# A change to a kernel

A Trainium2 kernel in raw Bass. Each change is traced through the code before it is run; then its result is given, and at the end why.

## The inputs

From the reference program:

~~~python
D_MODEL = 1024
BATCH = 1
SEQ = 512
DEPTH = 2
DEC_BATCH = 8
DEC_SEQ = 16
PAST_LEN = 1024
CHUNK = 64
HEAD_DIM = 64
H_RET = 6
H_SWA = 6
KV_SWA = 2
G_SWA = H_SWA // KV_SWA
H_CA = 4
MIX_WIDTH = (H_RET + H_SWA + H_CA) * HEAD_DIM
SWA_WINDOW = 128
SWA_PREV_CHUNKS = SWA_WINDOW // CHUNK
SWA_ROWS = SWA_PREV_CHUNKS * CHUNK
CA_PREV_CHUNKS = 8
CA_ROWS = CA_PREV_CHUNKS * CHUNK
REL_CLIP = 128
N_REL = 2 * REL_CLIP + 1
D_FF = 2816
CONV_W = 3
EPS = 1e-6
ROPE_BASE = 10000.0
NEG_INF = -1e30
SPLIT_HEADS = (H_RET, H_RET, H_RET, H_RET, H_SWA, KV_SWA, KV_SWA, H_CA, H_CA, H_CA)
SPLIT_SIZES = tuple(h * HEAD_DIM for h in SPLIT_HEADS)
IN_COLS = sum(SPLIT_SIZES)
kernel_name = "hybrid_streaming_encoder_step"
_drawn_inputs = setup_inputs
def setup_inputs(seed: int = 0) -> dict:
    key = jax.random.key(seed)
    ks = jax.random.split(key, 24)
    f32 = jnp.float32
    def nrm(k, shape, scale):
        return jax.random.normal(k, shape, f32) * scale
    swa_rows = min(SWA_ROWS, PAST_LEN)
    ca_rows = min(CA_ROWS, PAST_LEN)
    return {
        "x_prompt": nrm(ks[0], (BATCH, SEQ, D_MODEL), 1.0),
        "x_sample": nrm(ks[1], (DEC_BATCH, DEC_SEQ, D_MODEL), 1.0),
        "cache_swa_k": nrm(ks[2], (DEPTH, DEC_BATCH, swa_rows, KV_SWA, HEAD_DIM), 1.0),
        "cache_swa_v": nrm(ks[3], (DEPTH, DEC_BATCH, swa_rows, KV_SWA, HEAD_DIM), 1.0),
        "cache_ca_k": nrm(ks[4], (DEPTH, DEC_BATCH, ca_rows, H_CA, HEAD_DIM), 1.0),
        "cache_ca_v": nrm(ks[5], (DEPTH, DEC_BATCH, ca_rows, H_CA, HEAD_DIM), 1.0),
        "state_ret": nrm(ks[6], (DEPTH, DEC_BATCH, H_RET, HEAD_DIM, HEAD_DIM), 1.0),
        "state_ffn_conv": nrm(ks[7], (DEPTH, DEC_BATCH, CONV_W - 1, D_FF), 1.0),
        "w_in": nrm(ks[8], (DEPTH, D_MODEL, IN_COLS), D_MODEL ** -0.5),
        "w_out": nrm(ks[9], (DEPTH, MIX_WIDTH, D_MODEL), MIX_WIDTH ** -0.5),
        "attn_sinks": nrm(ks[10], (DEPTH, H_SWA), 0.5),
        "rel_bias_table": nrm(ks[11], (DEPTH, N_REL, H_CA), 0.1),
        "norm_mix": 1.0 + nrm(ks[12], (DEPTH, D_MODEL), 0.01),
        "norm_ffn": 1.0 + nrm(ks[13], (DEPTH, D_MODEL), 0.01),
        "w_gate": nrm(ks[14], (DEPTH, D_MODEL, D_FF), D_MODEL ** -0.5),
        "w_up": nrm(ks[15], (DEPTH, D_MODEL, D_FF), D_MODEL ** -0.5),
        "conv_w": nrm(ks[16], (DEPTH, CONV_W, D_FF), CONV_W ** -0.5),
        "conv_b": nrm(ks[17], (DEPTH, D_FF), 0.01),
        "w_down": nrm(ks[18], (DEPTH, D_FF, D_MODEL), D_FF ** -0.5),
        "norm_final": 1.0 + nrm(ks[19], (D_MODEL,), 0.01),
    }
def setup_inputs(seed=0):
    import zlib
    import numpy as np
    out = dict(_drawn_inputs(seed))
    spreads = {}
    factors = {'attn_sinks': 64.0,
     'rel_bias_table': 4.815,
     'norm_mix': 3.362,
     'norm_ffn': 4.892,
     'conv_b': 7.32,
     'norm_final': 32.353}
    for name, (base, spread) in spreads.items():
        noise = np.random.default_rng([zlib.crc32(name.encode()), seed]).standard_normal(out[name].shape)
        drawn = base * np.exp(spread * noise) if base else spread * noise
        out[name] = jnp.asarray(drawn.astype(out[name].dtype))
    for name, factor in factors.items():
        out[name] = (out[name] * factor).astype(out[name].dtype)
    return out
~~~

## The kernel

This version passes the check below. Parts that the changes do not touch are left out, as marked.

~~~python
import concourse.bass as bass
from concourse import mybir
from contextlib import ExitStack
F32 = mybir.dt.float32
F32R = mybir.dt.float32r
ALU = mybir.AluOpType
ACT = mybir.ActivationFunctionType
AX = mybir.AxisListType
DEPTH, D_MODEL, D_FF, HEAD_DIM = 2, 1024, 2816, 64
SEQ, STREAMS, STEP = 512, 8, 16
P = 128
PROMPT_BLOCKS = SEQ // P
BLOCKS = PROMPT_BLOCKS + 1
SAMPLE = PROMPT_BLOCKS
FRAMES = SEQ + STREAMS * STEP
# ... lines 16 to 19 left out
H_RET, H_SWA, KV_SWA, G_SWA, H_CA = 6, 6, 2, 3, 4
SWA_CACHE, CA_CACHE = 128, 512
# ... lines 22 to 26 left out
SWA_ROWS = H_SWA * STEP
# ... lines 28 to 36 left out
KEY_START = (6 * P, 10 * P, 14 * P, 0, 6 * P, 10 * P)
VALUES = GROUPS - 1
SLABS = 2
IN_UNITS = 24
RET_Q, RET_K, RET_V, RET_G, SWA_V, CA_V = 0, 3, 6, 9, 12, 13
SWA_OUT, CA_OUT, RET_OUT = 0, 3, 6
# ... lines 43 to 48 stand in the diff
FF_TILES = D_FF // P
FF_HALF = FF_TILES // FFN_HALVES
DOWN_SPLIT = (6, 5)
CONV_ROW = 2 + SEQ
CONV_STREAM = 2 + STEP
CONV_LEN = CONV_ROW + STREAMS * CONV_STREAM
CONV_OUT = CONV_LEN - 2
OUT_UNIT = IN_UNITS
FFN_UNIT = OUT_UNIT + KT
PLAIN = 3
# ... lines 59 to 86 left out
class Signal:
    def __init__(self, sem, keys):
        self.sem, self.keys = sem, list(keys)
        self.place = {k: n + 1 for n, k in enumerate(self.keys)}
        self.sent = 0
    def done(self, instruction, key):
        assert self.keys[self.sent % len(self.keys)] == key, (self.keys[self.sent % len(self.keys)], key)
        self.sent += 1
        return instruction.then_inc(self.sem, 1)
# ... lines 96 to 99 left out
    def wait(self, engine, layer, key):
        engine.wait_ge(self.sem, layer * len(self.keys) + self.place[key])
def build(nc, x_in, consts, w_in, w_out, w_gu, w_down, gains, gain_final, conv_par, sinks, sinks_rows, rel, rel_rows,
# ... lines 103 to 105 left out
    with ctx:
        def sb(name, shape, dt=F32, scope=ctx):
            return scope.enter_context(nc.sbuf_tensor(name, shape, dt))
        def sem(name):
            return ctx.enter_context(nc.semaphore(name))
        def signal(name, keys):
            return Signal(sem(name), keys)
# ... lines 113 to 129 left out
        with ExitStack() as under:
# ... lines 131 to 133 left out
            PTS = sb("PTS", [P, 1536], scope=under)
            ZS = sb("ZS", [P, STREAMS, P], scope=under)
            SWK = sb("SWK", [P, STREAMS, P], scope=under)
            SWV = sb("SWV", [P, STREAMS, P], scope=under)
        XNH = sb("XNH", [P, KT, FRAMES], F32R)
        XNL = sb("XNL", [P, KT, FRAMES], F32R)
# ... lines 140 to 171 left out
        T = sb("T", [P, BLOCKS, TOKEN_SLOTS, P])
        F = sb("F", [P, 8, FRAMES])
        SP = sb("SP", [P, PROMPT_BLOCKS, 3, P])
# ... lines 175 to 182 left out
        MS = sb("MS", [P, 5, P])
# ... lines 184 to 194 left out
        IDENT, ONES = const("ident"), const("ones")
# ... lines 196 to 232 left out
        jobs, taker = [], {}
        def job(key, engine):
            jobs.append(key)
            taker[key] = engine
# ... lines 237 to 245 left out
        def turn_jobs(unit):
# ... lines 247 to 249 left out
            if kind == "ca":
                return [("ca turn", i, h) for h in range(H_CA if i else 1)]
            if kind == "swa sample":
                return [("swas turn", a) for a in range(4)]
            return [("cas turn", i, a) for a in range(2)]
        def out_jobs(unit):
            kind, i = unit
# ... lines 257 to 262 stand in the diff
        CAS_BACK = ATT_UNITS.index(("ca sample", 3)) + 2
        SWA_SAMPLE = ATT_UNITS.index(("swa sample", 0))
        for u in ATT_UNITS[:2]:
            for k in score_jobs(u):
                job(k, "dve")
        for n in range(-1, len(ATT_UNITS)):
            for u in ATT_UNITS[n + 1:n + 2]:
                for k in turn_jobs(u):
                    job(k, "act")
# ... lines 272 to 292 stand in the diff
        RET_STEPS += [[("out", SAMPLE), ("sample state", 0)], [("sample state", 1), ("sample state", 2)], []]
        def ret_slots(b):
            return slice(RET_OUT, RET_OUT + 3) if b < SAMPLE else slice(RET_Q, RET_Q + 3)
        RET_JOBS = [k for step in RET_STEPS for k in step]
        RET_BANK = {"scores": 4, "state": 2, "out": 3}
# ... lines 298 to 310 left out
        def bank(key, width=512):
            return PSUM[:, (order[key] + FIRST_BANK) % 8, 0:width]
# ... lines 313 to 323 left out
        inverse = signal("inverse", ATT_UNITS)
# ... lines 325 to 328 left out
        ret_scaled, ret_gated = signal("ret_scaled", ["scaled"]), signal("ret_gated", ["gated"])
# ... lines 330 to 383 left out
        def block_start(b):
            return HALF_PROMPT if b == SAMPLE else P * b + 2 * HALF_SAMPLE * (b // 2)
        def block_cols(ap, b):
            return ap[:, block_start(b):block_start(b) + P]
        def mixed_cols(ap, b, first, n):
            return ap[:, first:first + n, block_start(b):block_start(b) + P]
# ... lines 390 to 447 left out
            return streams[:, a, :, 2:], GP[:, 2 + HALF_PROMPT * a:2 + HALF_PROMPT * (a + 1)]
        def conv_par_of(l, t):
            return lambda c: CONVP[:, bass.ds(l, 1), bass.ds(t, 1), c]
        def heads(ap):
# ... lines 452 to 457 stand in the diff
            return (2, 0) if i else (1, P)
        PS_ROWS = PS[0:SWA_ROWS, 0:STREAMS * (SWA_CACHE + STEP)].rearrange("p (b n) -> p b n", b=STREAMS)
        CA_WIDTH = CA_CACHE + STEP
        def sample_probs(i):
# ... lines 462 to 464 left out
        def ca_turned(i):
            return PTC if i else SPREAD[:, 512:1024]
# ... lines 467 to 469 left out
        def _(sp):
# ... lines 471 to 481 left out
            for l in range(DEPTH):
                for n in range(2 if l else 0):
                    load_unit(l, n, w_in[l, n])
                if l:
                    squares_step.wait(sp, l, ("mix", 0))
                sp.wait_ge(residual, l * RESIDUALS + KT)
                sp.dma_start(ST[:, :, :, :], ret_state[l]).then_inc(states_loaded, 16)
                for n in range(2, IN_UNITS):
                    load_unit(l, n, w_in[l, n, :, 0:unit_width(n)], width=unit_width(n))
                    if n == 10:
                        column_sums.wait(sp, l, "mix")
# ... lines 493 to 497 left out
                rotary_step.wait(sp, l, (SAMPLE, 4))
                sp.dma_start(STAB[:, :], rel_rows[l]).then_inc(rel_rows_loaded, 16)
                ret_done.wait(sp, l, ("out", SAMPLE))
                sp.dma_start(NS[:, :, :], ret_state_turned[l]).then_inc(turned_loaded, 16)
                sp.dma_start(TAB[:, :, :], rel[l]).then_inc(rel_loaded, 16)
                def load_keys(r):
                    att_done.wait(sp, l, ("cas scores", r - 1, 1))
                    for b2 in range(2):
                        sp.dma_start(CAK[:, b2, :, :], ca_kt[l, 2 * r + b2]).then_inc(cak_loaded[b2], 16)
                def load_values(r):
                    att_done.wait(sp, l, ("cas out", r - 1))
# ... lines 509 to 556 left out
        def _(pool):
# ... lines 558 to 591 left out
            nc.gpsimd.memset(MS[:, :, :], 0.0).then_inc(head_zeros, 1)
# ... lines 593 to 602 left out
            with pool.Fori(0, DEPTH) as l:
# ... lines 604 to 647 left out
                def ffn_tile(t):
# ... lines 649 to 658 left out
                    nc.gpsimd.tensor_tensor(prompt_of(YT[:, :]), prompt_of(UT[:, :]),
                                            halves(CT[:, 0:SEQ]), ALU.mult).then_inc(product_done, 1)
                    ct_streams = bass.AP(tensor=CT[:, :].tensor, offset=CT[:, CONV_ROW:].offset,
                                         ap=[CT[:, :].ap[0], [4 * CONV_STREAM, 2], [CONV_STREAM, 4], [1, STEP]])
                    nc.gpsimd.tensor_tensor(
                        sample_of(YT[:, :]).rearrange("p a (b t) -> p a b t", t=STEP),
                        sample_of(UT[:, :]).rearrange("p a (b t) -> p a b t", t=STEP),
                        ct_streams, ALU.mult).then_inc(product_done, 1)
                with pool.Fori(0, STREAMS) as b:
                    ffn_tile(2 * b)
                    for out, src in ((ca_kt_copy, ca_kt), (ca_v_copy, ca_v)):
                        pool.dma_start(out[l, b], src[l, b]).then_inc(copied, 16)
                    ffn_tile(2 * b + 1)
                for out, src in ((swa_kt_copy, swa_kt), (swa_v_copy, swa_v)):
                    pool.dma_start(out[l], src[l]).then_inc(copied, 16)
# ... lines 674 to 679 left out
            for a in range(2):
                cols = slice(HALF * a, HALF * (a + 1))
                pool.wait_ge(final_copied, len(POOL_TILES) + a + 1)
                for k in POOL_TILES:
                    nc.gpsimd.tensor_tensor(X[:, k, cols], X[:, k, cols], YT[:, cols], ALU.mult).then_inc(final_shared, 1)
# ... lines 685 to 688 left out
        def _(act):
            def hi(l, n, extra=0, width=KT * P):
# ... lines 691 to 694 left out
                nc.scalar.activation(WH[:, s, 0:width], RAW[:, s, 0:width], ACT.Copy).then_inc(hi_ready[s], 1)
            def norm(l, name):
# ... lines 697 to 700 left out
                first = {"mix": 5, "ffn": 4}[name]
# ... lines 702 to 731 left out
            def exps(l, u):
# ... lines 733 to 750 left out
                elif kind == "swa sample":
                    shift_ready.wait(act, l, (u, 0))
                    for a, k in enumerate(score_jobs(u)):
                        att_done.wait(act, l, k)
# ... lines 755 to 776 left out
            def take_turns(l, u):
                kind, i = u
                for m, k in enumerate(turn_jobs(u)):
                    att_done.wait(act, l, k)
                    if kind == "swa":
                        count, _ = swa_keys(i)
                        src = bank(k).rearrange("p (h n) -> p h n", h=2)[:, :, P * (2 - count):]
                        dst = PTS[:, 512 * m:512 * (m + 1)].rearrange("p (h n) -> p h n", h=2)[:, :, P * (2 - count):]
                    elif kind == "ca":
                        w = P * (i + 1) * (1 if i else H_CA)
                        src, dst = bank(k, w), ca_turned(i)[:, w * m:w * (m + 1)]
                    elif kind == "swa sample":
                        src, dst = bank(k, 4 * SWA_ROWS), PTS[:, 4 * SWA_ROWS * m:4 * SWA_ROWS * (m + 1)]
                    else:
# ... lines 791 to 796 stand in the diff
                act.dma_start(X[:, k, :], x_in[:, k, :]).then_inc(x_loaded[k], 16)
            act.wait_ge(head_zeros, 1)
            nc.scalar.activation(MEAN[:, 0:1], MS[:, 0, 0:1], ACT.Copy)
            def head_squares(tiles):
# ... lines 801 to 818 left out
            for l in range(DEPTH):
                for n in range(2, IN_UNITS):
# ... lines 821 to 823 left out
                    if n == 4:
                        act.wait_ge(const_loaded, 16)
                        norm(l, "mix")
                        rstd_ready.wait(act, l, "mix columns")
# ... lines 828 to 840 left out
                ret_root.done(nc.scalar.activation(VAR[:, :, :], VAR[:, :, :], ACT.Sqrt), "root")
                for n, u in enumerate(ATT_UNITS):
                    take_turns(l, u)
                    if n and n + 1 != SWA_SAMPLE:
                        for v in ATT_UNITS[n + 1:n + 2]:
# ... lines 846 to 863 stand in the diff
                    hi(l, OUT_UNIT + m)
                    if m > 2:
                        norm_hi(l, "ffn", 1, l * RESIDUALS + 2 * KT, [m - 3])
                product_wait(act, l, OUT_UNIT + KT - 1)
                norm_hi(l, "ffn", 1, l * RESIDUALS + 2 * KT, range(EARLY, KT))
                hi(l, FFN_UNIT + 1)
                norm(l, "ffn")
                def block_round(t, name):
# ... lines 872 to 883 left out
                    nc.scalar.activation(block_slot(t, name)[0], block_source(t, name), ACT.Copy).then_inc(block_hi, 1)
                def frame_round(name):
# ... lines 886 to 890 left out
                    nc.scalar.activation(out, frame_source(name), ACT.Copy).then_inc(frame_hi, 1)
                def tap(t):
# ... lines 893 to 896 left out
                    nc.scalar.activation(CT[:, :], GP[:, 2:], ACT.Copy, scale=conv_par_of(l, t)(2)).then_inc(tap_done, 1)
# ... lines 898 to 901 left out
                def y_round(t):
# ... lines 903 to 905 left out
                    nc.scalar.activation(YH[:, t % FF_HALF, :], YT[:, :], ACT.Copy).then_inc(y_hi, 1)
                def take_first(t):
# ... lines 908 to 910 left out
                    nc.scalar.activation(RS[:, 0:HALF], block_bank("a11"), ACT.Copy).then_inc(first_taken, 1)
# ... lines 912 to 920 left out
                def take_up_rows(t):
# ... lines 922 to 925 left out
                    nc.scalar.activation(halves(UT[:, :]), PSUM[:, 2:4, 0:HALF], ACT.Copy).then_inc(up_copied, 1)
# ... lines 927 to 1032 left out
        def _(dve):
# ... lines 1034 to 1058 left out
            def take(l, key, instruction):
                return out_dve.done(instruction, key)
# ... lines 1061 to 1135 left out
            def retention_variance(l):
                var = VAR[:, :, :].rearrange("p b h -> p (b h)")
                ret_stat.wait(dve, l, (SAMPLE, 4))
# ... lines 1139 to 1197 left out
            def take_scores(l, u):
                kind, i = u
                if kind == "swa":
                    count, w0 = swa_keys(i)
                    scores = PS[:, :].rearrange("p (h n) -> p h n", h=H_SWA)[:, :, w0:]
                    for part, (g, first, end) in enumerate(((0, 0, 4), (2, 4, 6))):
                        n = 2 if g == 0 else 1
                        for kv in range(KV_SWA):
                            k = ("swa scores", i, kv, g)
                            att_done.wait(dve, l, k)
# ... lines 1208 to 1212 left out
                        out_dve.wait(dve, l, k)
# ... lines 1214 to 1221 left out
                elif kind == "ca":
# ... lines 1223 to 1225 left out
                    for h, k in enumerate(score_jobs(u)):
                        att_done.wait(dve, l, k)
# ... lines 1228 to 1232 left out
                        if h % 2:
                            first, end = (h - 1, h + 1) if i else (0, H_CA)
                            shift = small(u, "shift", 4)[:, first:end]
                            out_dve.wait(dve, l, k)
                            row_max.done(nc.vector.tensor_scalar(shift, shift, -1.0, None, ALU.mult), (u, first // 2))
                elif kind == "swa sample":
                    shift = small(u, "shift", 8, SWA_ROWS)
                    for a, k in enumerate(score_jobs(u)):
                        att_done.wait(dve, l, k)
# ... lines 1242 to 1249 left out
                else:
                    p, top = sample_probs(i), small(u, "shift", 8)
                    for a, k in enumerate(score_jobs(u)):
                        att_done.wait(dve, l, k)
                        cols = slice(CA_CACHE, CA_WIDTH) if a else slice(0, CA_CACHE)
                        if a:
                            out_dve.wait(dve, l, score_jobs(u)[0])
                        take(l, k, biased_scores(p[:, cols], bank(k, STEP if a else CA_CACHE), STAB[:, cols],
                                                 top[:, 1 + a:2 + a], top[:, 1:2] if a else LOWEST))
                    out_dve.wait(dve, l, score_jobs(u)[-1])
                    row_max.done(nc.vector.tensor_scalar(top[:, 0:1], top[:, 2:3], -1.0, None, ALU.mult), (u, 0))
            def finish_probs(l, u):
                kind, i = u
                if kind == "swa sample":
                    out_act.wait(dve, l, score_jobs(u)[-1])
                else:
                    exp_done.wait(dve, l, (u, EXPS[kind] - 1))
                if kind == "swa":
                    sink_exp.wait(dve, l, u)
                    denominator.done(nc.vector.tensor_tensor(small(u, "den", 6), small(u, "sum", 6),
                                                             small(u, "sink", 6), ALU.add), u)
                    denominator.wait(dve, l, u)
                    inverse.done(nc.vector.reciprocal(small(u, "inv", 6), small(u, "den", 6)), u)
                elif kind == "ca":
                    inverse.done(nc.vector.reciprocal(small(u, "inv", 4), small(u, "sum", 4)), u)
                elif kind == "swa sample":
                    r = SWA_ROWS
                    sink_exp.wait(dve, l, u)
                    denominator.done(nc.vector.tensor_tensor(small(u, "den", 8, r), small(u, "sum", 8, r),
                                                             small(u, "sink", 8, r), ALU.add), u)
                    denominator.wait(dve, l, u)
                    inverse.done(nc.vector.reciprocal(small(u, "inv", 8, r), small(u, "den", 8, r)), u)
                    inverse.wait(dve, l, u)
# ... lines 1283 to 1289 left out
                else:
                    denominator.done(nc.vector.tensor_tensor(small(u, "den", 1), small(u, "sum", 1),
                                                             small(u, "sum", 8)[:, 1:2], ALU.add), u)
                    denominator.wait(dve, l, u)
                    inverse.done(nc.vector.reciprocal(small(u, "inv", 1), small(u, "den", 1)), u)
            def take_out(l, u):
                kind, i = u
                for a, k in enumerate(out_jobs(u)):
                    att_done.wait(dve, l, k)
# ... lines 1299 to 1308 stand in the diff
                            src = bank(k, 384).rearrange("p (b v g t) -> p v g b t", b=4, v=KV_SWA, g=G_SWA)[rows, kv]
                            dst = MS[rows, 0:3, 64 * a:64 * a + 64].rearrange("p g (b t) -> p g b t", t=STEP)
                            last = nc.vector.tensor_copy(dst, src)
                        take(l, k, last)
                    else:
                        inverse.wait(dve, l, u)
                        take(l, k, nc.vector.tensor_scalar(CO[:, i, :], bank(k, P), small(u, "inv", 1), None, ALU.mult))
# ... lines 1316 to 1323 left out
            for l in range(DEPTH):
                for n in range(2, IN_UNITS):
                    lo(l, n, width=unit_width(n))
                    if n == 4:
                        root_ready.wait(dve, l, "mix")
# ... lines 1329 to 1331 left out
                    if n == 8:
                        states_zeroed.done(nc.vector.memset(SP[:, :, :, :], 0.0), "states")
                        rstd_ready.wait(dve, l, "mix")
# ... lines 1335 to 1347 left out
                for n, u in enumerate(ATT_UNITS):
                    if n + 2 == SWA_SAMPLE:
                        finish_probs(l, ATT_UNITS[n + 2])
                    for v in ATT_UNITS[n + 3:n + 4]:
                        take_scores(l, v)
# ... lines 1353 to 1358 stand in the diff
                        place_swa_queries(l)
                    if n == OUT_WEIGHTS:
                        for m in range(2):
                            lo(l, OUT_UNIT + m)
                    if n == CAS_BACK:
                        att_done.wait(dve, l, ("cas back",))
                        for h2 in range(2):
                            rows = slice(64 * h2, 64 * h2 + 64)
# ... lines 1367 to 1385 stand in the diff
                        lo(l, OUT_UNIT + m + 2)
                    if 0 < m <= EARLY:
                        norm_lo(l, "ffn", 1, l * RESIDUALS + 2 * KT, [m - 1])
                norm_lo(l, "ffn", 1, l * RESIDUALS + 2 * KT, range(EARLY, KT))
# ... lines 1390 to 1411 left out
                def scale_frames(k):
                    nc.vector.scalar_tensor_tensor(out=XN[:, k, :], in0=X[:, k, :],
                                                   scalar=GAIN[:, bass.ds(l, 1), 1, k], in1=RS[:, :],
                                                   op0=ALU.mult, op1=ALU.mult).then_inc(frame_step, 1)
# ... lines 1416 to 1434 left out
                def take_gate(f):
                    product_wait(dve, l, FFN_UNIT, f)
                    gate_free(f)
                    nc.vector.tensor_tensor(halves(GP[:, 2:CONV_ROW]), prompt_sums(0), prompt_of(RS[:, :]),
                                            ALU.mult).then_inc(gate_copied, 1)
                    nc.vector.tensor_tensor(streams[:, :, :, 2:], sample_sums(0)
                                            .rearrange("p a (b t) -> p a b t", t=STEP),
                                            sample_of(RS[:, :]).rearrange("p a (b t) -> p a b t", t=STEP),
                                            ALU.mult).then_inc(gate_copied, 1)
# ... lines 1444 to 1448 left out
                def convolve(t):
                    n, par = l * FF_TILES + t, conv_par_of(l, t)
                    dve.wait_ge(tap_done, n + 1)
                    nc.vector.scalar_tensor_tensor(out=CT[:, :], in0=GP[:, 1:1 + CONV_OUT], scalar=par(1),
                                                   in1=CT[:, :], op0=ALU.mult, op1=ALU.add).then_inc(conv_step, 1)
                    dve.wait_ge(conv_step, CREDIT + 2 * n + 1)
                    nc.vector.scalar_tensor_tensor(out=CT[:, :], in0=GP[:, 0:CONV_OUT], scalar=par(0),
                                                   in1=CT[:, :], op0=ALU.mult, op1=ALU.add).then_inc(conv_step, 1)
                def y_rest(t):
# ... lines 1458 to 1460 left out
                    nc.vector.tensor_tensor(YL[:, t % FF_HALF, :], YT[:, :], YH[:, t % FF_HALF, :].bitcast(F32),
                                            ALU.subtract).then_inc(y_lo, 1)
# ... lines 1463 to 1536 left out
                for h in range(FFN_HALVES):
                    for t in range(FF_HALF if h else PLAIN + 1, FF_HALF * (h + 1)):
                        last, inner = t == FF_HALF * (h + 1) - 1, t != FF_HALF
                        first = t == PLAIN + 1
# ... lines 1541 to 1640 left out
        def _(pe):
# ... lines 1642 to 1652 left out
            def mixed(k):
# ... lines 1654 to 1656 left out
            def gated(k):
                return YH[:, k, :], YL[:, k, :]
            def product(l, n, parts, b, extra=0, tiles=KT, first=0, start=True, stop=True, ready=None):
                s = n % 2
                pe.wait_ge(lo_ready[s], CREDIT + unit_use(l, n, extra) + 1)
                for k in range(tiles):
                    if ready:
                        ready(k)
                    xh, xl = parts(first + k)
                    for w, x in ((WH, xh), (WH, xl), (WL, xh)):
                        for a in range(2):
                            last = nc.tensor.matmul(
                                PSUM[:, b + a, 0:HALF], w[:, s, P * k:P * (k + 1)],
                                x[:, HALF * a:HALF * (a + 1)],
                                start=start and k == 0 and w is WH and x is xh,
                                stop=stop and k == tiles - 1 and w is WL)
                last.then_inc(unit_used[s], 1)
            def sum_columns(l, name):
                pe.wait_ge(const_loaded, 16)
                squares_step.wait(pe, l, (name, 2 * KT - 2))
                first = {"mix": 5, "ffn": 4}[name]
# ... lines 1678 to 1728 left out
            def free_bank(l, key):
                n = order[key]
                if n >= 8:
                    taken(jobs[n - 8]).wait(pe, l, jobs[n - 8])
            def mm(out, w, x, start=True, stop=True):
                return nc.tensor.matmul(out, w, x, start=start, stop=stop)
# ... lines 1735 to 1756 left out
            def retention_out(l, b):
# ... lines 1758 to 1765 left out
                else:
                    token_ready.wait(pe, l, (VALUES, SAMPLE))
# ... lines 1768 to 1784 left out
            def retention_sample_state(l, a):
# ... lines 1786 to 1791 left out
                for c in range(2):
                    rows = slice(64 * c, 64 * c + 64)
                    first = KEY_START[2 * a + c]
                    last = mm(ret_bank(key)[rows], T[:, SAMPLE, RET_V + a, rows], SPREAD[:, first:first + 512])
                ret_done.done(last, key)
            def retention_step(l, f):
# ... lines 1798 to 1807 left out
                if f == 6:
                    ret_act.wait(pe, l, ("out", SAMPLE))
# ... lines 1810 to 1814 left out
            def scores(l, u):
# ... lines 1816 to 1831 left out
                for a, key in enumerate(score_jobs(u)):
# ... lines 1833 to 1848 left out
                    else:
                        for b2 in range(2):
                            b = 2 * i + b2
                            if a == 0:
                                queries_spread.wait(pe, l, "ca")
# ... lines 1854 to 1860 left out
            def turns(l, u):
                kind, i = u
                for a, key in enumerate(turn_jobs(u)):
# ... lines 1864 to 1871 left out
                    elif kind == "ca":
                        exp_done.wait(pe, l, (u, a if i else H_CA - 1))
# ... lines 1874 to 1876 left out
                    elif kind == "swa sample":
                        probs_scaled.wait(pe, l, u)
                        for c in range(4):
                            j = 4 * a + c
                            src = PS_ROWS[:, j, 0:SWA_CACHE] if j < STREAMS else ZS[0:SWA_ROWS, j - STREAMS, :]
                            last = nc.tensor.transpose(bank(key)[:, SWA_ROWS * c:SWA_ROWS * (c + 1)], src,
                                                       IDENT[0:SWA_ROWS, 0:SWA_ROWS])
                    else:
                        exp_done.wait(pe, l, (u, 2 if a else 0))
                        for c in range(1 if a else 4):
# ... lines 1887 to 1892 stand in the diff
                    free_bank(l, key)
                    turned_jobs = turn_jobs(u)
# ... lines 1895 to 1914 stand in the diff
                            out = bank(key)[:, SWA_ROWS * (b - 4 * a):SWA_ROWS * (b - 4 * a + 1)]
                            mm(out, SWV[:, b, :], PTS[:, SWA_ROWS * b:SWA_ROWS * (b + 1)], stop=False)
                            last = mm(out, T[:, SAMPLE, SWA_V, :],
                                      PTS[:, SWA_ROWS * (STREAMS + b):SWA_ROWS * (STREAMS + b + 1)], start=False)
                    else:
                        for b2 in range(2):
                            pe.wait_ge(cav_loaded[b2], 16 * (4 * l + i + 1))
                        for tb in range(5):
                            for b2 in range(2):
                                for pair in range(2):
                                    r0 = 32 * (2 * b2 + pair)
                                    c = P * tb + r0
# ... lines 1927 to 1932 stand in the diff
            pe.wait_ge(head_zeros, 1)
            for _ in range(6):
                nc.tensor.matmul(PSUM[:, 6, :], MS[:, 0, :], MS[:, 0:4, :].rearrange("p a n -> p (a n)"), start=True, stop=True)
            for l in range(DEPTH):
                for g in range(GROUPS):
                    for kk in range(KT // SLABS):
                        token_products(l, g, kk, (lambda k: normed_lo.wait(pe, l, ("mix", k))) if g == 0 else None,
# ... lines 1940 to 1942 left out
                for f in range(FEATURES):
# ... lines 1944 to 1946 left out
                    if FEATURE_BANK[f] == 6:
                        qk_ready.wait(pe, l, SAMPLE)
# ... lines 1949 to 1951 left out
                turns(l, ATT_UNITS[0])
                in_copied.wait(pe, l, FEATURES - 1)
                scores(l, ATT_UNITS[2])
                for n, u in enumerate(ATT_UNITS):
                    for v in ATT_UNITS[n + 1:n + 2]:
# ... lines 1957 to 1962 stand in the diff
                        out_dve.wait(pe, l, ("cas out", 3))
# ... lines 1964 to 1988 stand in the diff
                def up(f):
                    pe.wait_ge(up_copied, CREDIT + l * FF_TILES + f)
                    product(l, FFN_UNIT + 1, normed_ffn, 2, f)
                def block_product(t, name, moving, out, start, stop):
# ... lines 1993 to 2048 left out
                gate(0, ready=lambda k: normed_lo.wait(pe, l, ("ffn", k)))
# ... lines 2050 to 2071 left out
            squares_step.wait(pe, DEPTH, ("mix", 2 * KT - 4))
# ... lines 2073 to 2085 left out
def _constants():
# ... lines 2087 to 2095 left out
    inv = f32(1.0) / (f32(10000.0) ** (np.arange(half, dtype=f32) / f32(half)))
# ... lines 2097 to 2156 left out
    rel, rows = np.pad(reversed_bias, ((0, 0), (0, 0), (REL_PAD, 0)), mode="edge"), np.arange(P)
# ... lines 2158 to 2192 left out
        args.append(nc.dram_tensor(name, value.shape, mybir.dt.from_np(value.dtype), kind="ExternalInput").ap())
    for name, shape in outs.items():
        args.append(nc.dram_tensor(name, shape, F32, kind="ExternalOutput").ap())
# ... lines 2196 to 2221 left out
~~~

## The check

Each version is built for the chip and then run in the instruction-level simulator with its race detector on. The run must end, and the outputs must be finite and agree with the reference within bounds. A version can fail by a data race, a semaphore race, a deadlock, NaN or inf, wrong values, a read of memory that it has not written, or a refusal by the build. The simulator fills memory that was never written with NaN and refuses most reads of bytes that still belong to an earlier tile. The race detector takes semaphore waits and drains, with what follows from them, as order. Queue order serves between TensorE's matmuls and transposes, except in the row-tile case below; on another engine it does not order a compute instruction's write after an earlier compute instruction's read, whatever the distance. It also counts as data races, when nothing orders them, two engines on one PSUM bank and 32-partition quadrant, reads included; two matmuls from different row tiles of one tiling mode into one bank and quadrant; and two Pool instructions in which different Q7 cores both read or both write the same 16 partitions, the cores being counted from each operand's start partition. A wait on an engine's compute instruction covers its earlier compute instructions. Most reads of SBUF or PSUM bytes last written under another tensor's name are refused, padding included.

## Change 1, to the kernel above

~~~diff
--- before.py
+++ after.py
@@ -43,6 +43,7 @@
 SWA_Q, SWA_K, CA_Q, CA_K = 0, 3, 4, 6
 QUERY_FEATURES = (*range(SWA_Q, SWA_Q + G_SWA), *range(CA_Q, CA_Q + H_CA // 2))
 LOWEST = -3.0e38
+OUT_BANK = 4
 TOKEN_SLOTS = 15
 FFN_HALVES = 2
 EARLY = 6
@@ -257,6 +258,8 @@
             if kind == "swa sample":
                 return [("swas out", a) for a in range(2)]
             return [({"swa": "swa out", "ca": "ca out", "ca sample": "cas out"}[kind], i)]
+        def repeat_jobs(unit):
+            return [("repeat", *unit)] if unit[0] in ("swa", "ca") else []
         ATT_UNITS = [("ca sample", 0), ("ca", 0), ("ca sample", 1), ("swa", 1), ("ca sample", 2), ("swa", 2), ("ca sample", 3),
                      ("swa sample", 0), ("ca", 2), ("swa", 3), ("ca", 3), ("swa", 0), ("ca", 1)]
         OUT_WEIGHTS = 9
@@ -272,21 +275,26 @@
             for u in ATT_UNITS[n + 3:n + 4]:
                 for k in score_jobs(u):
                     job(k, "act" if u[0] == "swa sample" else "dve")
+            for u in ATT_UNITS[n + 1:n + 2]:
+                for k in repeat_jobs(u):
+                    job(k, "act")
+            if n == len(ATT_UNITS) - 1:
+                for b in range(BLOCKS):
+                    job(("mix", b), "dve")
             for u in ATT_UNITS[max(n, 0):n + 1]:
                 for k in out_jobs(u):
                     job(k, "dve")
             if n == CAS_BACK:
                 job(("cas back",), "dve")
-        MIX_JOBS = [(b, a) for a in range(2) for b in range(BLOCKS if a == 0 else SAMPLE)]
-        for b, a in MIX_JOBS:
-            job(("mix", b, a), "dve")
+        MIXED_PARTS = [("swa", 0), ("swa", 1), ("sample", 0), ("ca", 0), ("ca", 1)]
+        REPEATED = [u for u in ATT_UNITS if repeat_jobs(u)]
         order = {k: n for n, k in enumerate(jobs)}
-        FIRST_BANK = -len(jobs) % 8
+        FIRST_BANK = (OUT_BANK - len(jobs)) % 8
         att_done = signal("att_done", jobs)
         out_dve = signal("out_dve", [k for k in jobs if taker[k] == "dve"])
         out_act = signal("out_act", [k for k in jobs if taker[k] == "act"])
-        mixed_hi = signal("mixed_hi", ["sample"] + MIX_JOBS)
-        mixed_sample_lo = signal("mixed_sample_lo", ["sample"])
+        mixed_hi = signal("mixed_hi", list(range(BLOCKS)) + MIXED_PARTS)
+        mixed_lo = signal("mixed_lo", MIXED_PARTS)
         RET_STEPS = [[("scores", 0)]]
         for b in range(PROMPT_BLOCKS):
             RET_STEPS.append([("state", b), ("out", b), ("scores", b + 1)])
@@ -452,6 +460,21 @@
             return ap.rearrange("p s (h d) -> p (s h) d", d=HEAD_DIM)
         def small(u, what, n, rows=P):
             return SM[0:rows, ATT_UNITS.index(u) % 4, ("shift", "sum", "sink", "den", "inv").index(what), 0:n]
+        def repeated(u):
+            return SP[:, REPEATED.index(u) % 3, :, :]
+        def mixed_part(x, part):
+            kind, pair = part
+            if kind == "sample":
+                return mixed_cols(x, SAMPLE, 3, 5)
+            first, n = (3, G_SWA) if kind == "swa" else (3 + G_SWA, H_CA // 2)
+            start = block_start(2 * pair)
+            return x[:, first:first + n, start:start + 2 * P].rearrange("p s (b n) -> p s b n", b=2)
+        def mixed_source(part):
+            kind, pair = part
+            if kind == "sample":
+                return MS[:, :, :]
+            first, n = (SWA_OUT, G_SWA) if kind == "swa" else (CA_OUT, H_CA // 2)
+            return T[:, 2 * pair:2 * pair + 2, first:first + n, :].rearrange("p b s n -> p s b n")
         def spread(ap, shape):
             return ap.rearrange("p (h o) -> p h o", o=1).to_broadcast(shape)
         def swa_keys(i):
@@ -791,6 +814,14 @@
                         w = P if m else 512
                         src, dst = bank(k, w), TURNED[:, i % 2, 512 * m:512 * m + w]
                     out_act.done(nc.scalar.activation(dst, src, ACT.Copy), k)
+            def take_repeat(l, u):
+                for k in repeat_jobs(u):
+                    place, n = REPEATED.index(u), G_SWA if u[0] == "swa" else H_CA // 2
+                    att_done.wait(act, l, k)
+                    if place >= 3:
+                        out_dve.wait(act, l, out_jobs(REPEATED[place - 3])[0])
+                    out_act.done(nc.scalar.activation(repeated(u)[:, 0:n, :], bank(k, P * n)
+                                                      .rearrange("p (s n) -> p s n", s=n), ACT.Copy), k)
             act.dma_start(GAIN[:, :, :, :], gains).then_inc(gain_loaded, 16)
             act.dma_start(X[:, 0, :], x_in[:, 0, :]).then_inc(x_loaded[0], 16)
             for k in ACT_X:
@@ -846,18 +877,19 @@
                             exps(l, v)
                     if n + 2 == SWA_SAMPLE:
                         exps(l, ATT_UNITS[n + 2])
+                    take_repeat(l, u)
                     if n == OUT_WEIGHTS:
                         for m in range(2):
                             hi(l, OUT_UNIT + m)
-                out_dve.wait(act, l, out_jobs(ATT_UNITS[-1])[-1])
-                mixed_hi.done(nc.scalar.activation(mixed_cols(XNH, SAMPLE, 3, 5), MS[:, :, :],
-                                                   ACT.Copy), "sample")
-                for b, a in MIX_JOBS:
-                    att_done.wait(act, l, ("mix", b, a))
-                    n = 4 if b < SAMPLE else 3
-                    src = bank(("mix", b, a), n * P).rearrange("p (t n) -> p t n", t=n)
-                    mixed_hi.done(nc.scalar.activation(mixed_cols(XNH, b, 4 * a, n), src, ACT.Copy),
-                                  (b, a))
+                for b in range(BLOCKS):
+                    att_done.wait(act, l, ("mix", b))
+                    src = bank(("mix", b), 3 * P).rearrange("p (t n) -> p t n", t=3)
+                    mixed_hi.done(nc.scalar.activation(mixed_cols(XNH, b, 0, 3), src, ACT.Copy), b)
+                att_done.wait(act, l, out_jobs(ATT_UNITS[-1])[-1])
+                for part in MIXED_PARTS:
+                    if part[0] != "sample":
+                        out_dve.wait(act, l, out_jobs((part[0], 1 if part[0] == "ca" else 0))[0])
+                    mixed_hi.done(nc.scalar.activation(mixed_part(XNH, part), mixed_source(part), ACT.Copy), part)
                 act.wait_ge(state_stored, 16 * (l + 1))
                 act.wait_ge(once_loaded, ONCE)
                 for m in range(2, KT + 1):
@@ -1299,10 +1331,10 @@
                     if kind in ("swa", "ca"):
                         n = 6 if kind == "swa" else 4
                         slot = SWA_OUT if kind == "swa" else CA_OUT
-                        inverse.wait(dve, l, u)
+                        out_act.wait(dve, l, repeat_jobs(u)[0])
                         take(l, k, nc.vector.tensor_tensor(
-                            heads(T[:, i, slot:slot + n // 2, :]), bank(k, n * 64).rearrange("p (h d) -> p h d", h=n),
-                            spread(small(u, "inv", n), [P, n, HEAD_DIM]), ALU.mult))
+                            T[:, i, slot:slot + n // 2, :], bank(k, n * 64).rearrange("p (s n) -> p s n", n=P),
+                            repeated(u)[:, 0:n // 2, :], ALU.mult))
                     elif kind == "swa sample":
                         for kv in range(KV_SWA):
                             rows = slice(64 * kv, 64 * kv + 64)
@@ -1353,6 +1385,12 @@
                     if n + 2 != SWA_SAMPLE:
                         for v in ATT_UNITS[n + 2:n + 3]:
                             finish_probs(l, v)
+                    if n == len(ATT_UNITS) - 1:
+                        for b in range(BLOCKS):
+                            mixed_hi.wait(dve, l, b)
+                            src = bank(("mix", b), 3 * P).rearrange("p (t n) -> p t n", t=3)
+                            take(l, ("mix", b), nc.vector.tensor_tensor(mixed_cols(XNL, b, 0, 3), src,
+                                                                        mixed_cols(XNH, b, 0, 3).bitcast(F32), ALU.subtract))
                     take_out(l, u)
                     if n == 1:
                         in_copied.wait(dve, l, FEATURES - 2)
@@ -1367,19 +1405,13 @@
                             src = bank(("cas back",)).rearrange("p (b a h t) -> p h a b t", b=STREAMS, a=2, h=2)[rows, h2]
                             last = nc.vector.tensor_copy(MS[rows, 3:5, :].rearrange("p a (b t) -> p a b t", t=STEP), src)
                         take(l, ("cas back",), last)
-                mixed_hi.wait(dve, l, "sample")
-                mixed_sample_lo.done(nc.vector.tensor_tensor(mixed_cols(XNL, SAMPLE, 3, 5), MS[:, :, :],
-                                                             mixed_cols(XNH, SAMPLE, 3, 5).bitcast(F32), ALU.subtract),
-                                     "sample")
-                for b, a in MIX_JOBS:
-                    key, n = ("mix", b, a), 4 if b < SAMPLE else 3
-                    mixed_hi.wait(dve, l, (b, a))
-                    src = bank(key, n * P).rearrange("p (t n) -> p t n", t=n)
-                    take(l, key, nc.vector.tensor_tensor(mixed_cols(XNL, b, 4 * a, n), src,
-                                                         mixed_cols(XNH, b, 4 * a, n).bitcast(F32), ALU.subtract))
+                for part in MIXED_PARTS:
+                    mixed_hi.wait(dve, l, part)
+                    mixed_lo.done(nc.vector.tensor_tensor(mixed_part(XNL, part), mixed_source(part),
+                                                          mixed_part(XNH, part).bitcast(F32), ALU.subtract), part)
                 for m in range(KT):
                     product_wait(dve, l, OUT_UNIT + m)
-                    b = 2 * (m % 2)
+                    b = OUT_BANK + 2 * (m % 2)
                     nc.vector.tensor_tensor(halves(X[:, m, :]), PSUM[:, b:b + 2, 0:HALF], halves(X[:, m, :]), ALU.add)\
                         .then_inc(residual, 1)
                     if m < KT - 1:
@@ -1887,6 +1919,14 @@
                             src = ZC[:, i, :] if a else sample_probs(i)[:, P * c:P * (c + 1)]
                             last = nc.tensor.transpose(bank(key)[:, P * c:P * (c + 1)], src, IDENT)
                     att_done.done(last, key)
+            def repeats(l, u):
+                for key in repeat_jobs(u):
+                    free_bank(l, key)
+                    inverse.wait(pe, l, u)
+                    for s in range(G_SWA if u[0] == "swa" else H_CA // 2):
+                        pair = small(u, "inv", 8)[:, 2 * s:2 * s + 2]
+                        last = nc.tensor.transpose(bank(key)[:, P * s:P * (s + 1)], spread(pair, [P, 2, HEAD_DIM]), IDENT)
+                    att_done.done(last, key)
             def outs(l, u):
                 kind, i = u
                 for a, key in enumerate(out_jobs(u)):
@@ -1895,20 +1935,20 @@
                     out_act.wait(pe, l, turned_jobs[-1])
                     if kind == "swa":
                         first = 2 - swa_keys(i)[0]
-                        for g in range(G_SWA):
+                        for kb in range(first, 2):
                             for kv in range(KV_SWA):
-                                out = bank(key)[:, 64 * (2 * g + kv):64 * (2 * g + kv + 1)]
-                                for kb in range(first, 2):
-                                    c = 512 * g + 256 * kv + P * kb
-                                    last = mm(out, PTS[:, c:c + P], T[:, i - 1 + kb, SWA_V, 64 * kv:64 * kv + 64],
-                                              start=kb == first, stop=kb == 1)
+                                rows = slice(64 * kv, 64 * kv + 64)
+                                probs = PTS[:, :].rearrange("p (g n) -> p g n", g=G_SWA)[:, :, 256 * kv + P * kb:][:, :, 0:P]
+                                last = mm(bank(key, G_SWA * P)[rows].rearrange("p (g n) -> p g n", g=G_SWA),
+                                          T[:, i - 1 + kb, SWA_V, rows], probs, start=kb == first, stop=kb == 1)
                     elif kind == "ca":
-                        for h in range(H_CA):
+                        for pair in range(H_CA // 2):
                             for kb in range(i + 1):
-                                c = P * ((i + 1) * h + kb)
-                                last = mm(bank(key)[:, 64 * h:64 * h + 64], ca_turned(i)[:, c:c + P],
-                                          T[:, kb, CA_V + h // 2, 64 * (h % 2):64 * (h % 2) + 64],
-                                          start=kb == 0, stop=kb == i)
+                                for a2 in range(2):
+                                    rows = slice(64 * a2, 64 * a2 + 64)
+                                    c = P * ((i + 1) * (2 * pair + a2) + kb)
+                                    last = mm(bank(key)[rows, P * pair:P * pair + P], T[:, kb, CA_V + pair, rows],
+                                              ca_turned(i)[:, c:c + P], start=kb == 0, stop=kb == i)
                     elif kind == "swa sample":
                         pe.wait_ge(swa_values_loaded, 16 * (l + 1))
                         for b in range(4 * a, 4 * a + 4):
@@ -1927,6 +1967,14 @@
                                     v = (CAV[:, b2, tb, P * pair:P * (pair + 1)] if tb < 4
                                          else T[:, SAMPLE, CA_V + pair, :])
                                     last = mm(bank(key, P)[r0:r0 + 32], TURNED[:, i % 2, c:c + 32], v, start=tb == 0, stop=tb == 4)
+                    att_done.done(last, key)
+            def turn_retention(l):
+                ret_gated.wait(pe, l, "gated")
+                for b in range(BLOCKS):
+                    key = ("mix", b)
+                    free_bank(l, key)
+                    for c in range(3):
+                        last = nc.tensor.transpose(bank(key)[:, P * c:P * c + P], T[:, b, ret_slots(b).start + c, :], IDENT)
                     att_done.done(last, key)
             for s in unit_used:
                 nc.tensor.sem_inc(s, CREDIT)
@@ -1957,6 +2005,10 @@
                         turns(l, v)
                     for v in ATT_UNITS[n + 3:n + 4]:
                         scores(l, v)
+                    for v in ATT_UNITS[n + 1:n + 2]:
+                        repeats(l, v)
+                    if n == len(ATT_UNITS) - 1:
+                        turn_retention(l)
                     outs(l, u)
                     if n == CAS_BACK:
                         free_bank(l, ("cas back",))
@@ -1964,25 +2016,17 @@
                         for i in range(4):
                             last = nc.tensor.transpose(bank(("cas back",))[:, P * i:P * (i + 1)], CO[:, i, :], IDENT)
                         att_done.done(last, ("cas back",))
-                ret_gated.wait(pe, l, "gated")
-                for b, a in MIX_JOBS:
-                    key = ("mix", b, a)
-                    free_bank(l, key)
-                    if (b, a) == MIX_JOBS[0]:
-                        out_dve.wait(pe, l, out_jobs(ATT_UNITS[-1])[-1])
-                    for c in range(4 if b < SAMPLE else 3):
-                        t = 4 * a + c
-                        slot = ret_slots(b).start + t if t < 3 else t - 3
-                        last = nc.tensor.transpose(bank(key)[:, P * c:P * c + P], T[:, b, slot, :], IDENT)
-                    att_done.done(last, key)
-                mixed_sample_lo.wait(pe, l, "sample")
                 def mixed_ready(k):
-                    if k % 4 == 0:
-                        out_dve.wait(pe, l, ("mix", SAMPLE, 0) if k == 0 else ("mix", SAMPLE - 1, 1))
+                    if k == 0:
+                        out_dve.wait(pe, l, ("mix", SAMPLE))
+                    elif k == 3:
+                        mixed_lo.wait(pe, l, ("sample", 0))
+                    elif k == 3 + G_SWA:
+                        mixed_lo.wait(pe, l, ("ca", 1))
                 for m in range(KT):
                     if m >= 2:
                         pe.wait_ge(residual, l * RESIDUALS + KT + m - 1)
-                    product(l, OUT_UNIT + m, mixed, 2 * (m % 2), ready=mixed_ready if m == 0 else None)
+                    product(l, OUT_UNIT + m, mixed, OUT_BANK + 2 * (m % 2), ready=mixed_ready if m == 0 else None)
                 def gate(f, ready=None):
                     pe.wait_ge(gate_copied, CREDIT + 2 * (l * FF_TILES + f))
                     product(l, FFN_UNIT, normed_ffn, 0, f, ready=ready)
~~~

### Trace

1. The hunks in order.
   - Constant `OUT_BANK = 4`.
   - `repeat_jobs`: one job per swa/ca unit, seven in all.
   - Job order: repeats of unit n+1 follow the scores of n+3; five `("mix", b)` jobs go before the last unit's outs; the nine old mix jobs go. `FIRST_BANK` becomes `(4 - len(jobs)) % 8`. `mixed_hi` and `mixed_lo` get new keys.
   - Views `repeated` (SP, three slots), `mixed_part`, `mixed_source`.
   - ScalarE `take_repeat` copies PSUM to SP; its tail makes the mix and part copies.
   - VectorE `take_out` multiplies by `repeated`; its tail makes the XNL rests; the residual reads banks 4 to 7.
   - TensorE `repeats`, feature-major `outs`, `turn_retention`, and the output product into banks 4 to 7.

2. Job order against TensorE order. The list per n is turns(n+1), scores(n+3), repeats(n+1), mix at n=12, outs(n), cas back. TensorE issues turns, scores, repeats, `turn_retention`, `outs`, cas back. At n=-1 the list gives turns(unit 0), scores(unit 2), repeats(unit 0); unit 0 is "ca sample", so its repeat list is empty, which fits the unchanged lines before the loop. Unit 1, ("ca", 0), gets its repeat at n=0. `done` asserts the order and it holds.

3. ScalarE order for `out_act`. Keys in job order: turns(n+1), swa-sample scores, repeats(n+1). ScalarE at loop n does `take_turns(u_n)`, exps, `take_repeat(u_n)`. `exps(ATT_UNITS[7])` stands under n+2==7, at n=5. Job list: swa-sample scores are appended at n+3=7, n=4, after turns(5) and before repeats(5). On ScalarE, turns(5) and exps(unit 7) come at iteration 5, then `take_repeat(unit 5)`. The order is turns(5), swas scores, repeat(5), and agrees. The new call is after that exps line.

4. VectorE order for `out_dve`. At iteration n VectorE does `take_scores(n+3)`, `finish_probs`, mix at n=12, `take_out(n)`, cas back. The list has the same order. CAS_BACK = 6+2 = 8 is unaffected.

5. Could the three engines wait on each other? TensorE `repeats(n+1)` waits `inverse` of unit n+1. VectorE produces that in `finish_probs(n+2)` at iteration n, so unit n+1 was finished at VectorE iteration n-1, before `take_out(n-1)`. Unit 1's inverse is made in left-out lines before the loop or at n=-1. At n=6, unit 7 is finished early at n=5; it has no repeat. `take_scores(n+3)` at VectorE n needs TensorE scores(n+3) at n, before repeats(n+1). `take_out(n)` waits repeat(n) on ScalarE, whose transpose TensorE issued at n-1. ScalarE `take_repeat(n)` needs only that, plus `out_dve` of three repeats earlier. With place 3, REPEATED = ca0, swa1, swa2, ca2, swa3, ca3, swa0, ca1: that is eight units, not seven, correcting step 1. REPEATED[3] is unit 8 and REPEATED[0] unit 1. No cycle.

6. Bank waits. `free_bank` needs the job eight earlier taken. At n=0: turns(1) 1, scores(3) 6 (the line for part has kv and g, so 4 jobs), repeat, out. At n=12 only the five mix jobs and one out run. The job eight before belongs mostly to the iteration before. A heavy point: n=4 has turns(5) 3, scores(7) 3 (the swas score list has left-out length), repeat, out. The out key of n=4 then looks back eight, to an out or score of n=3. The scores of unit 6 are taken on VectorE at iteration 3, before `take_out(3)`, and need nothing from TensorE later. The swas score jobs are taken by ScalarE at iteration 5, after turns(5). Could TensorE need one of those eight jobs later before ScalarE reaches iteration 5? ScalarE iteration 4 needs turns(4), exps(unit 5), which need VectorE's row max at iteration 2; no circular need appears. `shift_ready` for exps(7) comes from VectorE `take_scores(7)` at iteration 4. At n=5: turns(6), scores(8), repeat(6) none, outs(5). `take_repeat(5)`'s transpose is issued at n=4. It closes.

7. End of the chain, n=12. Order: turns none, mix 0 to 4, out of unit 12. TensorE `turn_retention` waits `ret_gated`, formerly waited after all. ScalarE: after loop 12, mix copies; `take_repeat(12)` first. VectorE at iteration 12 waits `mixed_hi` b, subtracts, then `take_out(12)`. ScalarE parts: waits `att_done` of the last out, then `out_dve` of ca 1. `("swa", pair)` waits swa out 0, unit 11; swa units 1, 2, 3 are earlier on VectorE, so T of all four is written. `("ca", pair)` waits ca out 1, the last; pairs 0 and 1 covered. "sample" parts read MS, 0:3 from swas out at unit 7 and 3:5 from cas back at n=8, both before swa out 0. Covered.

   Who produces `ret_gated`? That sits in left-out lines; formerly TensorE waited for it after outs(12). If VectorE gates after its whole loop, a deadlock follows. The `ret_root` line on ScalarE is printed before the attention loop; the `ret_scaled` and `ret_gated` emission is not printed, so the lines do not tell. Pool is the plausible place, since only Pool lines 604 to 647 and VectorE 1353 to 1385 remain, the latter shown in part.

8. PSUM bank numbers. `bank` = (order + FIRST_BANK) % 8 with FIRST_BANK+len = 4 mod 8, so the last job is bank 3 and the last eight are 4, 5, 6, 7, 0, 1, 2, 3. Backward: ca out 1 → 3; mix 4..0 → 2, 1, 0, 7, 6; before those, n=11: out swa 0 → 5, repeat of unit 12 → 4. So the product m=0 writes 4 and 5, m=1 writes 6 and 7. Bank 4 (repeat) was read by ScalarE, bank 5 by VectorE for swa out 0, 6 and 7 by mix 0 and 1. The product waits `out_dve` ("mix", SAMPLE), later than swa out 0 on VectorE; VectorE's out waited `out_act` of repeats only for unit 11, but mix 4's `mixed_hi` wait means ScalarE passed `take_repeat(12)`. Ordered. The gate writes banks 0, 1 with `gate_copied` credit: bank 0, 1 hold mix 2, 3, taken. `up` writes 2, 3: bank 3's ca out 1 is taken before part ("ca",1). Formerly residual banks 0 to 3 were awaited by the gate; now there is no need, except FFN left-out uses of 4 to 7. The sum_columns "ffn" line has `first` 4, its matmuls, in left-out lines, writing banks 4 and up.

9. That last point is sharp: "first = {"mix": 5, "ffn": 4}". TensorE `sum_columns(l, "ffn")` writes banks from 4, after `squares_step` (ffn, 14), squares that read X after residual 7 on VectorE for k up to 7. Squares of the last tiles follow residual m=7 (banks 6, 7) and m=6 (4, 5). The wait key 2*KT-2=14 concerns tile 7, so residual 7 was read. Ordered.

10. Next layer's start: attention banks begin at FIRST_BANK shifted by 4 plus the count change. `free_bank` gives no wait for the first eight jobs (n < 8). Their banks cover all eight; earlier users are features and retention: `RET_BANK` {scores 4, state 2, out 3} and FEATURE_BANK. Job-count change: -9 +5 +8 = +4, and +4 from OUT_BANK: old FIRST = -L, new = 4-(L+4) = -L. FIRST_BANK is unchanged, so the opening jobs keep their banks. But the retention runs interleaved: RET_BANK banks are fixed, and the first eight jobs run `scores(ATT_UNITS[0..1])`, unchanged, turns(0), scores(2). How many of them precede the first repeat? Unit 0: 2, unit 1: 4 (ca score list, `h % 2` with four heads), turns 2 → 8, so the inserted jobs have waits.

11. Operands. Repeat transpose: input `spread(pair,[P,2,64])` from SM [P,2] with zero step, 128 columns, so out[row, token] = inv[token, head of row]; identity is fp32, out 128×128 F32. `spread` rearranges "p (h o) -> p h o" to broadcast; stationary operand with step 0 in the last dim, 2-D free. The transpose as a matmul takes the data as one operand. The builder's flattening of a 3-D stationary is not known; the Trainium skill bars no zero step in a free dim. For swa, pair covers heads 2s, 2s+1 of the six. Old output columns: heads 2g+kv, matching rows 64*kv and slot g. SM slot `% 4`: inv of unit n+1 is overwritten by unit n+5, whose `finish_probs` is at VectorE iteration n+3, after `take_out(n+1)`, which waits the repeat. Closed.

12. `outs` swa: out rows 64kv:64kv+64, width 384, three runs of 128; stationary T[keys, 64] (M=64), moving PTS[keys, 3 groups, 128], K=128. Column tiles 0 and 64, both full row tile, so not different row tiles. `first_mm` clears only the quadrants written: kv=0 quadrants 0 and 1, kv=1 quadrants 2 and 3. The kb loop outside kv is safe. The ca pairs: pair 0 columns 0:128, rows 0 and 64; pair 1's start=True clears the bits of the bank on those rows, but pair 0's group is already finished (pair is outer). Safe. `probs` slicing `[:, :, 256*kv+P*kb:][:, :, 0:P]` fits 512.

13. take_out view. `bank(k, n*64).rearrange("p (s n) -> p s n", n=P)` gives 384/128 = 3 or 2 slots; T[:, i, slot:slot+n//2, :] is feature-major [features, tokens]. in0 PSUM, in1 SBUF SP: one PSUM input, legal. SWA_OUT = 0..2 and CA_OUT = 3..4. T slots formerly held SWA_OUT in the same places. In block SAMPLE nothing changes. `mixed_source` swa reads T[:, 2p:2p+2, 0:3, :] as [p, 3, 2, 128].

14. XNH and block_start. block_start: 0, 128, 2→256+2*HALF_SAMPLE*1 = 384 with HALF_SAMPLE 64, 512; SAMPLE at HALF_PROMPT = 256. The sample block therefore sits at 256:384 contiguous, and block pairs are contiguous: 0:256 and 384:640. `mixed_part` start block_start(2*pair) with 2P columns is right. Slots: 3:6 swa, 6:8 ca, matching t-3.

15. SP as a buffer. It held retention states: `states_zeroed` memset on VectorE at n==8, state copies, TensorE reads in retention_out. First repeat writes at ScalarE iteration 1 with only `att_done`. Are retention_out's SP reads over? TensorE runs retention_step with features, and `ret_act` ("out", SAMPLE) is awaited at f==6, before the attention repeats; TensorE instructions complete in order, so ScalarE's wait on the repeat covers earlier TensorE reads. SP size [P, 4, 3, P]: slots 0 to 2 in the 4-block dim, [3, P] each; fits. Next layer's memset on VectorE at n==8: repeats' readers are VectorE `take_out` in the same queue; write after read on one non-TensorE engine needs a semaphore wait or an explicit drain. VectorE has since waited `mixed_hi` parts, and ScalarE's ("ca", 1) waited `out_dve` of ca out 1. Earlier VectorE instructions are covered. ScalarE's SP writes: VectorE waited `out_act`. Pool state stores from SP, if any, stand in left-out lines before.

16. XNH and XNL writes by retention mixes. Formerly XNH mixing began after all outs; now at n=12, slots 0:3. Readers of XNH are the input products on TensorE, earlier than the mix transposes. VectorE's XNL writes wait `mixed_hi`, likewise. In layer 1 the same. T retention slots: block b RET_OUT 6:9, SAMPLE RET_Q, read by transposes under `ret_gated`. The old wait `out_dve` last-out before transposes covered T out slots, now not read by TensorE. Write of T in layer 1 slots 0..4 by the token products' takers: earlier ScalarE reads of T in parts are awaited by VectorE `mixed_hi`, and ("ca",1) is the last part. For VectorE own reads in parts, TensorE `mixed_lo` waits at k==6 cover it and every later product.

17. mixed_ready. k=0 waits mix SAMPLE; k=3 waits ("sample",0), third in order, covering swa 0 and 1; k=6 waits ("ca",1), all. XNH is covered because each rest waits `mixed_hi`. PTS between units: swa PTS rewritten by take_turns of later units after att_done; unchanged form. Bank read pairs: ScalarE and VectorE on one mix bank are separated by `mixed_hi`.

18. Weighing. Counts, banks, orders and the reuse of SP close. The riskiest new access is the SP write by `take_repeat`, closed by `att_done.wait(act, l, k)` and by `out_dve.wait(act, l, out_jobs(REPEATED[place - 3])[0])`. What remains open is the builder's treatment of the broadcast stationary and the unseen emission of `ret_gated`. The forecast is a pass.

Verdict before the run: it passes the check (chance of passing: 73 in 100).

### Result

The version was refused by the build.

~~~text
AssertionError: matmul: the stationary operand (lhsT) lowers to [[160, 128], [1, 2], [0, 64]], which must be a [K, M] pattern with exactly one free dimension (got 3 dims including the partition dim); slice or rearrange lhsT so its free dims merge (the compiler back end: "RHS AP can only have one free dimension")
  line 2240, in kernel: build(nc, *args)
  line 1672, in build: @block.tensor
  line 2009, in _: repeats(l, v)
  line 1928, in repeats: last = nc.tensor.transpose(bank(key)[:, P * s:P * (s + 1)], spread(pair, [P, 2, HEAD_DIM]), IDENT)
~~~

## Trying a fix

The message refuses the stationary operand of the transpose in `repeats`, which the change added. `pair = small(u, "inv", 8)[:, 2 * s:2 * s + 2]` has two head columns; `spread(pair, [P, 2, HEAD_DIM])` gives each 64 zero-step repeats. The pattern is [160, 128] over partitions, [1, 2] over heads and [0, 64] over repeats. No single step walks both free dims, so they cannot merge, and only one is allowed. Step 11 left this question open. A repair must supply a stationary with one free dim while rows 0 to 63 still get head 2s and rows 64 to 127 head 2s+1. One product per head does so, with no new buffer or semaphore. The other added stationaries, in `outs` and `turn_retention`, are plain slices of `T` with one free dim.

~~~diff
--- before.py
+++ after.py
@@ -1925,6 +1925,8 @@
                     inverse.wait(pe, l, u)
                     for s in range(G_SWA if u[0] == "swa" else H_CA // 2):
-                        pair = small(u, "inv", 8)[:, 2 * s:2 * s + 2]
-                        last = nc.tensor.transpose(bank(key)[:, P * s:P * (s + 1)], spread(pair, [P, 2, HEAD_DIM]), IDENT)
+                        for a2 in range(2):
+                            head = small(u, "inv", 8)[:, 2 * s + a2:2 * s + a2 + 1]
+                            last = mm(bank(key)[64 * a2:64 * a2 + 64, P * s:P * (s + 1)],
+                                      head.to_broadcast([P, HEAD_DIM]), IDENT)
                     att_done.done(last, key)
             def outs(l, u):
~~~

Each stationary becomes 128 partitions by one zero-step dim of 64, and the identity product puts that head's inverse on its 64 rows. Both column halves use all 128 rows, so no row tiles differ, and the last product still carries the one `att_done` increment. New risks are `to_broadcast` on a two-dim slice and a zero-step stationary. The refusal also hid everything later: the unprinted place of `ret_gated`, the reuse of `SP`, and the new views. These leave a moderate doubt. Chance of passing: 72 in 100.

The patched version passed the check.

The run confirms that the build accepts a one-head stationary with a zero step and that the outputs agree; the patched version was not run on a chip. The patch cures the fault and adds no wait. It gives up one transpose of 128 columns per slot for two products of 64 with `IDENT`. The pass also covers the doubts about `ret_gated`, `SP` and the new views. The other added stationaries need no mending.

## Why change 1 failed

The deciding rule is the build's own: outside the DoubleRow perf modes, a stationary operand has exactly one free dimension once its free dims merge. Two with counts above 1, as here, merge only if the outer step equals the inner step times the inner count, here 0 × 64 = 0 against 1. Before the change the broadcast of `small(u, "inv", n)` was an input of the VectorE multiply in `take_out`, which the build accepted with its two free dimensions.

On a chip. The build refuses this version, so no program exists and nothing reaches a chip.

The trace in hindsight. Step 11 went wrong. It had the operand in hand, "SM [P,2] with zero step, 128 columns", and even the phrase "3-D stationary", then left "The builder's flattening of a 3-D stationary is not known" as an open point and step 18 forecast a pass. Writing out the two steps would have shown that no flattening gives one free dimension. The multi-dimensional `probs` pattern in `outs` is a moving operand, and the build accepts it in the patched version. The worry about the zero step itself was unfounded: the patched version keeps it and passes.

Smaller slips: step 1 says seven repeats, and step 5's "eight units, not seven" is right. Step 6 gives scores(3) as both 6 and 4; the printed loop over `part` and `kv` gives 4. Step 7 says that only Pool lines 604 to 647 and VectorE lines 1353 to 1385 remain for `ret_gated`, but ScalarE lines 828 to 840 and VectorE lines 1335 to 1347 are left out too, so its grounds for Pool do not hold. Step 10 counts four score jobs for unit 1, `("ca", 0)`, but with i = 0 the line `first, end = (h - 1, h + 1) if i else (0, H_CA)` fits two, since four would negate the shift twice under one key. Its count also leaves out scores(2), turns(1) and scores(3), which precede the first repeat too, so its conclusion that the inserted jobs have waits still holds.

To carry over. When a change hands a broadcast or rearranged view to a matmul or transpose as its stationary operand, write out its [step, count] pairs and check that the free dimensions merge into one.
